# A change to a kernel

A Trainium2 kernel in raw Bass. Each change is traced through the code before it is run; then its result is given, and at the end why.

## The inputs

From the reference program:

~~~python
D_MODEL = 1024
BATCH = 1
SEQ = 256
DEPTH = 2
D_FF = 2816
FFN_RES_SCALE = 0.5
RMS_EPS = 1e-6
PLE_DIM = 256
QBLK = 128
A_HEADS = 8
A_KV_HEADS = 2
A_GROUP = A_HEADS // A_KV_HEADS
A_HEAD_DIM = 64
WINDOW = 128
B_HEADS = 8
B_Q_LORA = 256
B_KV_LORA = 128
B_NOPE_DIM = 64
B_ROPE_DIM = 32
B_V_DIM = 64
ROPE_THETA = 10000.0
C_HEADS = 16
C_HEAD_DIM = 64
FORGET_BIAS_CENTER = 3.0
N_EVEN = (DEPTH + 1) // 2
N_ODD = DEPTH // 2
EVEN_IN_SPLITS = (A_HEADS * A_HEAD_DIM, A_KV_HEADS * A_HEAD_DIM, A_KV_HEADS * A_HEAD_DIM, B_Q_LORA, B_KV_LORA, B_ROPE_DIM)
EVEN_IN_DIM = A_HEADS * A_HEAD_DIM + 2 * A_KV_HEADS * A_HEAD_DIM + B_Q_LORA + B_KV_LORA + B_ROPE_DIM
EVEN_MIX_DIM = A_HEADS * A_HEAD_DIM + B_HEADS * B_V_DIM
ODD_MIX_DIM = C_HEADS * C_HEAD_DIM
ODD_IN_DIM = 3 * ODD_MIX_DIM + C_HEADS
DEPTH_2 = 1
N_MEM = 256
EPS = 1e-6
NEG = -1e30
MOBA_HEADS = 8
MOBA_HD = 64
MOBA_WIDTH = MOBA_HEADS * MOBA_HD
MOBA_BLOCK = 256
MOBA_TOPK = 3
Q_CHUNK = 128
GMLP_GROUPS = 8
def setup_inputs(seed=0):
    out = dict(first_inputs(seed))
    for name, value in second_inputs(seed + 1).items():
        if name != "x":
            out[name + "_2"] = value
    return out
def setup_inputs(seed=0):
    import zlib
    import numpy as np
    out = dict(_drawn_inputs(seed))
    spreads = {}
    factors = {'ple_norm': 2.811,
     'ev_sinks': 3.7,
     'ev_cq_norm': 4.412,
     'ev_ckv_norm': 3.123,
     'norm_mix_g_2': 4.866,
     'gmlp_norm_g_2': 8.0,
     'norm_xa_g_2': 8.0,
     'norm_mem_g_2': 8.0,
     'norm_ffn_g_2': 30.88,
     'final_g_2': 31.968}
    for name, (base, spread) in spreads.items():
        noise = np.random.default_rng([zlib.crc32(name.encode()), seed]).standard_normal(out[name].shape)
        drawn = base * np.exp(spread * noise) if base else spread * noise
        out[name] = __import__('jax').numpy.asarray(drawn.astype(out[name].dtype))
    for name, factor in factors.items():
        out[name] = (out[name] * factor).astype(out[name].dtype)
    return out
~~~

## The kernel

This version passes the check below. Parts that the changes do not touch are left out, as marked.

~~~python
from contextlib import ExitStack
import concourse.bass as bass
from concourse import mybir
import numpy as np
F32 = mybir.dt.float32
F32R = mybir.dt.float32r
U32 = mybir.dt.uint32
BF16 = mybir.dt.bfloat16
ACT = mybir.ActivationFunctionType
ALU = mybir.AluOpType
AX = mybir.AxisListType.X
P = 128
T, D = 256, 1024
NT, KC = T // P, D // P
BLK, UB = 512, 4
# ... lines 16 to 18 left out
EPS = 1e-6
# ... lines 20 to 26 left out
HEADS_P, NKEYS, TOPK = 8, 128, 16
NEG = -1e30
WHOLE_ROWS, PART_COLS = 4, 4
N_CAND = WHOLE_ROWS * TOPK + (TOPK - WHOLE_ROWS) * PART_COLS
OCT = 8
# ... lines 32 to 37 stand in the diff
    ffn = NFC * 3
    plan = []
    for l in range(DEPTH):
        plan.append((f"ffa{l}", ffn))
        if l == 0:
            plan += [("ev_in", 6), ("uq", 1), ("ukv", 1), ("ev_out", units(D, D))]
        else:
            plan += [("od_in", units(D, 3 * D)), ("od_out", units(D, D))]
# ... lines 46 to 50 left out
N_UNITS = sum(n for _, n in stream_plan())
# ... lines 52 to 57 left out
GAINS, N_GAINS = columns(
    [(f"{n}{l}", KC) for l in range(DEPTH) for n in ("ffa", "mix", "ffb", "ple")]
    + [("cq", QLORA // P), ("ckv", 1), ("mix2", KC), ("xa", KC), ("mem", KC), ("ffn", KC), ("final", KC), ("bs", G_GRP)])
CONSTS, N_CONSTS = columns(
# ... lines 62 to 86 left out
class Signal:
    def __init__(self, sem):
        self.sem, self.count, self.value, self.counted = sem, 0, {}, False
    def mark(self, *name):
        self.count += 1
        self.value[name] = self.count
        return self.sem, 1
    def also(self, *name):
        self.value[name] = self.count
    def __getitem__(self, name):
        name = name if isinstance(name, tuple) else (name,)
        return self.sem, self.value[name] if self.counted else 0
# ... lines 99 to 104 left out
def build(nc, a, stop=None):
    with ExitStack() as ctx:
        def sb(name, cols, dt=F32):
            return ctx.enter_context(nc.sbuf_tensor(name, [P] + list(cols), dt))
        def sem(name):
            return ctx.enter_context(nc.semaphore(name))
        pe_done, act_done = Signal(sem("pe_done")), Signal(sem("act_done"))
# ... lines 112 to 118 stand in the diff
        mem_loaded, keys_loaded, final_g_loaded = sem("mem_loaded"), sem("keys_loaded"), sem("final_g_loaded")
        out_stored = sem("out_stored")
        chunk_parked, table_parked = [sem(f"chunk_parked{i}") for i in range(3)], [sem(f"table_parked{i}") for i in range(3)]
        chunk_read, table_loaded = [sem(f"chunk_read{i}") for i in range(4)], [sem(f"table_loaded{i}") for i in range(3)]
        raw = sb("raw", [RING, UB, BLK])
        w_hi, w_lo = sb("w_hi", [RING, UB, BLK], F32R), sb("w_lo", [RING, UB, BLK], F32R)
        h = sb("h", [NT, D])
        x_hi, x_lo = sb("x_hi", [KC, T], F32R), sb("x_lo", [KC, T], F32R)
        a_hi, a_lo = sb("a_hi", [EC, T], F32R), sb("a_lo", [EC, T], F32R)
        mid = sb("mid", [NT, BLK])
        gated = sb("gated", [EC, T])
        gains, consts = sb("gains_sb", [N_GAINS]), sb("consts_sb", [N_CONSTS])
        small = sb("small", [128])
# ... lines 132 to 136 left out
        bank = [ctx.enter_context(nc.psum_tensor(f"bank{b}", [P, BLK], F32)) for b in range(8)]
        ACC, GU, TR = (0, 1, 2, 3), (4, 5), (6, 7)
# ... lines 139 to 146 left out
        def const(name):
            at, n = CONSTS[name]
            return consts[:, at:at + n]
        def gain(name, k):
            return gains[:, GAINS[name][0] + k:GAINS[name][0] + k + 1]
        def rstd(t, col=0):
            return small[:, col + 4 + t:col + 5 + t]
        def h_tile(t):
            return h[:, t, :]
        def h_chunk(t, k):
            return h[:, t, k * P:(k + 1) * P]
        def trig(name, half, heads):
            tab = const(name).rearrange("p (t c f) -> p t c f", t=NT, c=2)
            return [tab[:, :, c, :].unsqueeze(2).broadcast_to([P, NT, heads, half]) for c in range(2)]
# ... lines 161 to 166 stand in the diff
        for name, n in stream_plan():
            first[name] = at
            at += n
        stored = list(range(N_UNITS))
        for l in range(DEPTH):
            p0 = first[f"ple_proj{l}"]
            stored[p0:p0 + 5] = [p0 + 4] + list(range(p0, p0 + 4))
        def load_unit(sp, u):
            if u >= RING:
                sp.wait_ge(*dve_done["w_lo", u - RING])
            size = P * UB * BLK
            sp.dma_start(raw[:, u % RING, :, :].rearrange("p b n -> p (b n)"),
                         a["w"][stored[u] * size:(stored[u] + 1) * size].rearrange("(p n) -> p n", p=P)).then_inc(unit_loaded[u % RING], 16)
        def split_hi(act, u):
            if u < N_UNITS:
                act.wait_ge(unit_loaded[u % RING], 16 * (u // RING + 1))
                if u >= RING:
                    act.wait_ge(*pe_done["used", u - RING])
                act.activation(w_hi[:, u % RING, :, :], raw[:, u % RING, :, :], ACT.Copy).then_inc(*act_done.mark("w_hi", u))
        def split_lo(e, u):
            if u < N_UNITS:
# ... lines 188 to 193 stand in the diff
            return u % RING
        def product(pe, out, s, b, width, hi, lo, start, stop):
            pe.matmul(out, hi, w_hi[:, s, b, 0:width], start=start, stop=False)
            pe.matmul(out, hi, w_lo[:, s, b, 0:width], start=False, stop=False)
            return pe.matmul(out, lo, w_hi[:, s, b, 0:width], start=False, stop=stop)
        def transpose_to(pe, out, src):
            return pe.transpose(out, src, ident[0:src.shape[0], 0:src.shape[0]])
        def wait_h(e, prev, half):
            if prev is None:
                e.wait_ge(x_loaded[half], 16)
            else:
                e.wait_ge(*dve_done["h", prev, half])
        def tensor_lift(pe, key, src, k0, chunks, b):
# ... lines 207 to 210 left out
            last.then_inc(*pe_done.mark("lift", key, k0))
        def scalar_lift(act, key, k0, chunks, b, gain_of, hi):
            act.wait_ge(*pe_done["lift", key, k0])
            for k in range(k0, min(k0 + 2, chunks)):
                act.activation(hi[:, k, :], bank[b][:, (k - k0) * T:(k - k0 + 1) * T], ACT.Copy,
                               scale=gain_of(k) if gain_of else 1.0).then_inc(*act_done.mark("lift_hi", key, k))
            act_done.also("lift_hi", key, k0)
        def vector_lift(dve, key, k0, chunks, b, gain_of, hi, lo):
            dve.wait_ge(*act_done["lift_hi", key, k0])
            for k in range(k0, min(k0 + 2, chunks)):
                part = bank[b][:, (k - k0) * T:(k - k0 + 1) * T]
                if gain_of:
                    dve.scalar_tensor_tensor(lo[:, k, :], part, gain_of(k), f32(hi[:, k, :]), ALU.mult,
                                             ALU.subtract).then_inc(*dve_done.mark("lift_lo", key, k))
                else:
                    dve.tensor_tensor(lo[:, k, :], part, f32(hi[:, k, :]),
                                      ALU.subtract).then_inc(*dve_done.mark("lift_lo", key, k))
            dve_done.also("lift_lo", key, k0)
        def wait_lift(pe, key, k):
# ... lines 230 to 235 stand in the diff
                    act.wait_ge(*act_done["square", key, t - 1])
                act.activation(junk[:, 0:width], src(t), ACT.Square,
                               accum_out=small[:, col + t:col + t + 1]).then_inc(*act_done.mark("square", key, t))
        def vector_mean(dve, key, width, col):
            dve.wait_ge(*act_done["square", key, 1])
            dve.tensor_scalar(small[:, col + 2:col + 4], small[:, col:col + 2], 1.0 / width, EPS,
                              ALU.mult, ALU.add).then_inc(*dve_done.mark("mean", key))
        def pool_root(pool, key, col):
            pool.wait_ge(*dve_done["mean", key])
            pool.tensor_tensor(small[:, col + 4:col + 6], small[:, col + 2:col + 4], const("power"),
                               ALU.pow).then_inc(*pool_done.mark("rstd", key))
        def tensor_normed(pe, key, prev, part, banks=(6, 7, 2, 3)):
# ... lines 248 to 263 stand in the diff
        def x_at(first=0):
            return (lambda k: x_hi[:, first + k, :]), (lambda k: x_lo[:, first + k, :])
        def a_at(first=0):
            return (lambda k: a_hi[:, first + k, :]), (lambda k: a_lo[:, first + k, :])
        def mixed_at():
            return ((lambda k: a_hi[:, k, :] if k < 4 else x_hi[:, k, :]),
                    (lambda k: a_lo[:, k, :] if k < 4 else x_lo[:, k, :]))
        def tensor_unit(pe, u, operand, chunks, ks, pair, width, base=0, ready=None, between=None, name=None):
            hi, lo = operand
            s = u % RING
            for t in range(NT):
# ... lines 275 to 281 left out
                last.then_inc(*pe_done.mark("unit", u, t))
# ... lines 283 to 302 left out
        def vector_to_h(dve, stage, n):
            pair = ((4, 5), (0, 1))[n]
            for t in range(NT):
                dve.wait_ge(*pe_done["block", stage, n, t])
                cols = h[:, t, n * BLK:(n + 1) * BLK]
                dve.tensor_tensor(cols, bank[pair[t]][:, :], cols, ALU.add).then_inc(*dve_done.mark("h", stage, n, t))
            dve_done.also("h", stage, n)
        def ffn_up(n, c):
            return first[n] + (2 * c if c < 2 else 3 * c - 2)
        def ffn_down(n, c):
# ... lines 313 to 319 stand in the diff
                    if i == 0 and t == 1 and between:
                        between()
                    for k in range(UB):
                        kk = i * UB + k
                        if ready and t == 0:
                            ready(kk)
                        last = product(pe, bank[GU[t]][:, :], s, k, BLK, x_hi[:, kk, t * P:(t + 1) * P],
                                       x_lo[:, kk, t * P:(t + 1) * P], kk == 0, kk == KC - 1)
                    last.then_inc(*pe_done.mark("unit", u + i, t))
# ... lines 329 to 345 left out
        def tensor_back(pe, key, c):
# ... lines 347 to 350 left out
                for t in range(NT):
                    at = f * T + t * P
                    last = transpose_to(pe, bank[TR[b]][:, at:at + P], mid[:, t, b * FC + f * P:b * FC + (f + 1) * P])
# ... lines 354 to 360 stand in the diff
                    pe.wait_ge(*dve_done["mid", n, c - 1, t])
                tensor_up(pe, n, c, ffn_up(n, c), free=free, meanwhile=lambda c=c: tensor_back(pe, n, c - 1))
                if c >= 2:
# ... lines 364 to 366 left out
                    pe_done.also("used", ffn_down(n, c - 2))
# ... lines 368 to 377 left out
        def scalar_ffn(act, n, prev, hand):
            def silu(c):
                for t in range(NT):
                    act.wait_ge(*pe_done["up", n, c, t])
                    act.activation(gated[:, 2 * (c % 2) + t, :], bank[GU[t]][:, 0:FC], ACT.Silu,
                                   scale=rstd(t)).then_inc(*act_done.mark("silu", n, c, t))
            def hi(c):
                b = c % 2
# ... lines 386 to 393 stand in the diff
                split_hi(act, ffn_up(n, c) + LEAD)
                split_hi(act, ffn_up(n, c) + 1 + LEAD)
                hi(c - 1)
# ... lines 397 to 403 left out
        def vector_ffn(dve, n, prev, hand):
            def both(c):
                if c >= 2:
                    dve.wait_ge(*pe_done["back", n, c - 2])
                for t in range(NT):
                    dve.wait_ge(*act_done["silu", n, c, t])
                    dve.scalar_tensor_tensor(mid[:, t, c % 2 * FC:(c % 2 + 1) * FC], bank[GU[t]][:, FC:2 * FC], rstd(t),
                                             gated[:, 2 * (c % 2) + t, :], ALU.mult,
                                             ALU.mult).then_inc(*dve_done.mark("mid", n, c, t))
            def lo(c):
                b = c % 2
                dve.wait_ge(*act_done["a_hi", n, c])
# ... lines 416 to 423 stand in the diff
                split_lo(dve, ffn_up(n, c) + LEAD)
                split_lo(dve, ffn_up(n, c) + 1 + LEAD)
# ... lines 426 to 435 left out
        def vector_acc_to_h(dve, stage, key, c, scale, half):
            dve.wait_ge(*pe_done["down", key, c, half])
            for t in range(NT):
                cols = h[:, t, half * BLK:(half + 1) * BLK]
                dve.scalar_tensor_tensor(cols, bank[2 * t + half][:, :], scale, cols, ALU.mult,
                                         ALU.add).then_inc(*dve_done.mark("h", stage, half, t))
            dve_done.also("h", stage, half)
# ... lines 443 to 461 left out
        def scalar_ple_start(act, l, prev):
            act.wait_ge(p_loaded, 16 * (l + 1))
            act.wait_ge(*pe_done["used", ffn_down(f"ffb{l}", NFC - 2)])
            act.activation(a_hi[:, 2:4, :], ple_in, ACT.Copy).then_inc(*act_done.mark("ple_a_hi", l))
            scalar_normed(act, f"ple{l}", 0, f"ple{l}", prev, PLE_BANKS)
        def scalar_ple(act, l, prev, hand):
            key, g0, p0 = f"ple{l}", first[f"ple_gate{l}"], first[f"ple_proj{l}"]
            def gate(n):
                for t in range(NT):
                    act.wait_ge(*pe_done["block", key, n, t])
                    act.activation(ple_gate[:, t, n * BLK:(n + 1) * BLK], bank[GATE_BANKS[n][t]][:, :], ACT.Sigmoid,
                                   scale=rstd(t)).then_inc(*act_done.mark("ple_gate", l, n, t))
# ... lines 474 to 482 left out
        def vector_ple_start(dve, l):
            dve.wait_ge(*act_done["ple_a_hi", l])
            dve.tensor_tensor(a_lo[:, 2:4, :], ple_in, f32(a_hi[:, 2:4, :]),
                              ALU.subtract).then_inc(*dve_done.mark("ple_a_lo", l))
            vector_normed(dve, f"ple{l}", 0, f"ple{l}", PLE_BANKS)
        def vector_ple(dve, l, hand):
            key, g0, p0 = f"ple{l}", first[f"ple_gate{l}"], first[f"ple_proj{l}"]
            def adds(n):
                for t in range(NT):
                    cols = slice(n * BLK, (n + 1) * BLK)
                    dve.wait_ge(*act_done["ple_gate", l, n, t])
                    dve.wait_ge(*pe_done["block", key, "proj", n, t])
                    dve.tensor_tensor(ple_gate[:, t, cols], bank[PROJ_BANKS[n][t]][:, :], ple_gate[:, t, cols],
                                      ALU.mult).then_inc(*dve_done.mark("ple_gated", l, n, t))
                    dve.wait_ge(*dve_done["ple_gated", l, n, t])
                    dve.tensor_tensor(h[:, t, cols], h[:, t, cols], ple_gate[:, t, cols],
                                      ALU.add).then_inc(*dve_done.mark("h", key, n, t))
# ... lines 500 to 513 left out
        def tensor_turn(pe, key, src, rows, i, m, b, free=()):
# ... lines 515 to 547 left out
        class Attention:
# ... lines 549 to 563 left out
            def outs(self, r):
                rn, rh = self.steps[r]
                for i, c in enumerate((rh, rh + 1) if self.wide else (rh // 2,)):
                    cols = slice(rn * P, (rn + 1) * P)
# ... lines 568 to 625 left out
            def vector_step(self, dve, s):
# ... lines 627 to 662 left out
                if self.at(s - 1):
                    r, m = s - 1, len(self.keys(self.steps[s - 1][0])) * P
                    dve.wait_ge(*dve_done["inverse", key, r])
                    for j in range(2):
                        cols = self.ex[:, r % 3, j * m:(j + 1) * m]
# ... lines 668 to 710 left out
        def tensor_even(pe, prev, hand):
# ... lines 712 to 746 left out
            for s in range(att_a.n_steps):
# ... lines 748 to 751 left out
                if s < 8:
                    src, name, i, b, _, _ = turn_latent(s)
# ... lines 754 to 793 left out
        def scalar_even(act, prev, hand):
# ... lines 795 to 822 left out
            for s in range(att_a.n_steps):
                att_a.scalar_step(act, s)
                if s < 8 and s % 2 == 0:
                    _, name, i, b, scale, dst = turn_latent(s)
# ... lines 827 to 830 left out
        def vector_even(dve, hand):
# ... lines 832 to 873 left out
            for s in range(att_a.n_steps):
                att_a.vector_step(dve, s)
                if s < 8 and s % 2:
                    _, name, i, b, scale, dst = turn_latent(s)
# ... lines 878 to 887 left out
        WC, SC = DC + 2, DC ** -0.5
# ... lines 889 to 903 left out
        def turn_c(half, j):
            i = 2 * (j % 4)
            src, name, scale, dst = ((q_in, f"qc{half}", SC, qt_c), (k_in, f"kc{half}", 1.0, kt_c))[j // 4]
            return (lambda t, x: src[:, t, 8 * half + x, :]), name, i, j % 4, scale, dst[:, 8 * half:8 * half + 8, :]
        def tensor_turn_c(pe, half):
# ... lines 909 to 911 left out
            for j in range(8):
                src, name, i, b, _, _ = turn_c(half, j)
# ... lines 914 to 916 left out
        def tensor_odd(pe, prev, hand):
            o0 = first["od_in"]
            def unit(i):
# ... lines 920 to 976 left out
        def scalar_odd(act, prev, hand):
# ... lines 978 to 995 left out
            for half in range(2):
                for j in range(0, 8, 2):
                    _, name, i, b, scale, dst = turn_c(half, j)
# ... lines 999 to 1006 left out
        def vector_odd(dve, hand):
# ... lines 1008 to 1041 left out
            for half in range(2):
                for j in range(1, 8, 2):
                    _, name, i, b, scale, dst = turn_c(half, j)
# ... lines 1045 to 1114 left out
        def tensor_moba(pe, prev, hand):
            m0, mo, gm, kv, o2 = (first[n] for n in ("in2", "moba", "gmlp", "xkv", "out2"))
            def unit(i):
# ... lines 1118 to 1129 left out
            for j in range(4):
                src, name, i, _, _ = turn_m(j)
# ... lines 1132 to 1204 left out
        def scalar_moba(act, prev, hand):
# ... lines 1206 to 1227 left out
            for j in (0, 2):
                _, name, i, scale, places = turn_m(j)
# ... lines 1230 to 1268 left out
        def vector_moba(dve, hand):
# ... lines 1270 to 1298 left out
            for j in (1, 3):
                _, name, i, scale, places = turn_m(j)
# ... lines 1301 to 1381 left out
        def tensor_cross(pe, prev, hand):
            q0 = first["xq"]
# ... lines 1384 to 1404 left out
        def scalar_cross(act, prev, hand):
            q0 = first["xq"]
# ... lines 1407 to 1418 left out
        def vector_cross(dve, hand):
            q0 = first["xq"]
# ... lines 1421 to 1431 left out
        N_CHUNKS, N_OCT = NKEYS // EC, T // OCT
        Q_UNITS, UPS = 2 * N_BLK, 2 * (N_BLK + N_CHUNKS)
        N_SLOTS = UPS + 2 * N_CHUNKS
        PIECE = 16
        N_PIECES, N_TABLES, N_STAGES, N_READS = NKEYS // PIECE, 3, 3, 4
# ... lines 1437 to 1459 left out
        second_hi = (a_hi[:, :, :], x_hi[:, 0:EC, :], x_hi[:, EC:KC, :])
        second_lo = (a_lo[:, :, :], x_lo[:, 0:EC, :], x_lo[:, EC:KC, :])
# ... lines 1462 to 1464 left out
        q0 = first["peer_q"]
# ... lines 1466 to 1478 left out
                tensor_turn(pe, ("peer", n), lambda t, i: qn[:, t, (PER * n + i) * P:(PER * n + i + 1) * P], P, 2 * step, 2,
                            step, free)
# ... lines 1481 to 1499 left out
        def vector_eight(dve, key, lists, second):
            cols = slice(8, 16) if second else slice(0, 8)
# ... lines 1502 to 1583 left out
        def vector_thirds(dve):
# ... lines 1585 to 1589 left out
            dve.tensor_tensor(routed[:, 4, :], rest, routed[:, 3, :], ALU.subtract).then_inc(*dve_done.mark("rest", 3))
        def scalar_by_rank(act, side):
            act.wait_ge(*dve_done["routed", "where"])
            act.activation(by_rank[side], keys_of[:, :, side, :].unsqueeze(3).broadcast_to([P, n_pairs, TOPK, TOPK]),
                           ACT.Copy).then_inc(*act_done.mark("routed", "ranked", side))
# ... lines 1595 to 1602 left out
        def vector_hot(dve, o):
            slot = o % N_STAGES
            def token_cols(row):
                cols = routed[:, row, o * OCT:(o + 1) * OCT].rearrange("p (o t) -> p o t", t=2)
# ... lines 1607 to 1620 left out
        def tensor_scatter(pe, o):
            slot, banks = o % N_STAGES, ((0, 1), (2, 3))[o % 2]
# ... lines 1623 to 1630 left out
        def scalar_table(act, o):
# ... lines 1632 to 1634 left out
            for i in range(2):
                act.activation(oct_table[:, o % N_STAGES, :, 4 * i:4 * i + 4, :].rearrange("p q t j -> p t q j"),
                               bank[((0, 1), (2, 3))[o % 2][i]][:, :].rearrange("p (t q j) -> p t q j", t=4, q=N_PIECES),
                               ACT.Copy).then_inc(*act_done.mark("table", o))
        def park_table(sp, o):
            sp.wait_ge(*act_done["table", o])
# ... lines 1641 to 1643 left out
        def load_table(sp, piece):
            if piece < N_TABLES:
                for i in range(N_STAGES):
                    sp.wait_ge(table_parked[i], 16 * len(range(i, N_OCT, N_STAGES)))
            else:
                sp.wait_ge(*dve_done["weighed", (piece - N_TABLES + 1) * (PIECE // EC) - 1, 1])
# ... lines 1650 to 1653 left out
        def down_slot(c):
            return UPS + 2 * c
        def evacuate(act, n):
            for t in range(NT):
                act.wait_ge(*pe_done["block", "wide", n, t])
                psum = bank[PAIRS_P[n % 2][t]][:, :]
                if n < N_BLK:
                    act.activation(qn[:, t, n * BLK:(n + 1) * BLK], psum, ACT.Copy,
                                   scale=rstd(t)).then_inc(*act_done.mark("evacuated", n, t))
                else:
# ... lines 1664 to 1666 left out
                    act.activation(stages[c % N_STAGES][:, t, :], psum, ACT.Gelu_apprx_tanh,
                                   scale=rstd(t)).then_inc(*act_done.mark("evacuated", n, t))
        def park_chunk(sp, c):
            sp.wait_ge(*act_done["evacuated", N_BLK + c, 1])
            sp.dma_start(parked_a[c], stages[c % N_STAGES]).then_inc(chunk_parked[c % N_STAGES], 16)
        def read_chunk(sp, c):
            sp.wait_ge(chunk_parked[c % N_STAGES], 16 * (c // N_STAGES + 1))
            if c >= N_READS:
                sp.wait_ge(*pe_done["back", "peer", c - N_READS, 1])
            sp.dma_start(read[:, c % N_READS, :, :], parked_a[c]).then_inc(chunk_read[c % N_READS], 16)
        def back_banks(c):
            return PAIRS_P[(c - 1) % 2] if c else (0, 1)
        def tensor_chunk_back(pe, c):
            pe.wait_ge(chunk_read[c % N_READS], 16 * (c // N_READS + 1))
            if c in (1, 2):
                pe.wait_ge(*act_done["evacuated", N_BLK + N_CHUNKS - 3 + c, 1])
            elif c > 2:
                pe.wait_ge(*dve_done["weighed", c - 2, 1])
            for b in range(2):
# ... lines 1686 to 1689 left out
                last.then_inc(*pe_done.mark("back", "peer", c, b))
        def vector_weigh(dve, c):
            j, piece = c * EC % PIECE, c * EC // PIECE
            dve.wait_ge(table_loaded[piece % N_TABLES], 16 * (piece // N_TABLES + 1))
            if c:
                dve.wait_ge(*act_done["second_hi", c - 1])
                dve.wait_ge(*dve_done["second_lo", c - 1])
            for b in range(2):
                dve.wait_ge(*pe_done["back", "peer", c, b])
                dve.tensor_tensor(gated[:, 2 * b:2 * b + 2, :],
                                  bank[back_banks(c)[b]][:, :].rearrange("p (f t) -> p f t", f=2),
                                  tables[:, piece % N_TABLES, :, j + 2 * b:j + 2 * b + 2].rearrange("p t j -> p j t"),
                                  ALU.mult).then_inc(*dve_done.mark("weighed", c, b))
        def scalar_second(act, c):
            for b in range(2):
                act.wait_ge(*dve_done["weighed", c, b])
                act.activation(second_hi[c % 3][:, 2 * b:2 * b + 2, :], gated[:, 2 * b:2 * b + 2, :],
                               ACT.Copy).then_inc(*act_done.mark("second_hi_part", c, b))
            act_done.also("second_hi", c)
        def vector_second(dve, c):
            for b in range(2):
                dve.wait_ge(*act_done["second_hi_part", c, b])
# ... lines 1712 to 1717 stand in the diff
            if i == 0:
                pe.wait_ge(*act_done["second_hi", c])
                pe.wait_ge(*dve_done["second_lo", c])
            if c == 0 and i == 0:
                pe.wait_ge(*dve_done["weighed", 0, 1])
            for half in range(2):
                for f in (2 * i, 2 * i + 1):
                    for t in range(NT):
                        last = product(pe, bank[2 * t + half][:, :], s, 2 * (f - 2 * i) + half, BLK,
                                       second_hi[c % 3][:, f, t * P:(t + 1) * P], second_lo[c % 3][:, f, t * P:(t + 1) * P],
                                       c == 0 and f == 0, c == N_CHUNKS - 1 and f == EC - 1)
                last.then_inc(*pe_done.mark("down", "peer", c, half))
            pe_done.also("used", u)
        def tensor_peer(pe, prev):
# ... lines 1732 to 1737 stand in the diff
                n, k0 = s // 2, UB * (s % 2)
                take(pe, q0 + s)
                if n >= 2 and not k0:
                    pe.wait_ge(*act_done["evacuated", n - 2, 1])
                tensor_unit(pe, q0 + s, x_at(), KC, range(k0, k0 + UB), PAIRS_P[n % 2], BLK,
# ... lines 1743 to 1753 left out
        def scalar_peer(act, prev):
            for s in range(N_SLOTS):
# ... lines 1756 to 1769 left out
                if s == 32:
                    act.wait_ge(*pe_done["routed", "expv"])
                    act.activation(routed[:, 2, :], bank[0][:, 0:T], ACT.Copy).then_inc(*act_done.mark("routed", "weight"))
                if s == 37:
                    act.wait_ge(*pe_done["routed", "col_i"])
                    act.activation(routed[:, 0:2, :].rearrange("p a b -> p (a b)"), bank[1][:, :],
                                   ACT.Copy).then_inc(*act_done.mark("routed", "at"))
# ... lines 1777 to 1780 left out
        def vector_peer(dve):
            for s in range(N_SLOTS):
                if s == 1:
                    dve.tensor_copy(iota_rep[:, :, :], const("iota").unsqueeze(2).broadcast_to([P, NKEYS, 2])).then_inc(
# ... lines 1785 to 1807 left out
                late = s >= UPS - 2 and s % 2 == 0 and s < UPS - 2 + 2 * N_CHUNKS
                if late:
                    vector_weigh(dve, (s - UPS + 2) // 2)
                split_lo(dve, q0 + s + LEAD)
                if s == 0:
# ... lines 1813 to 1820 stand in the diff
            pool_root(pool, "ffn", 0)
            for i in (1, 2):
                pool.wait_ge(chunk_parked[i], 16 * len(range(i, N_CHUNKS, N_STAGES)))
            pool.dma_start(final_row, a["final_g"].partition_broadcast(P)).then_inc(final_g_loaded, 16)
        def sync_peer(sp):
            for s in range(N_SLOTS):
                if q0 + s + LEAD + RING < N_UNITS:
                    load_unit(sp, q0 + s + LEAD + RING)
                if s % 2 == 0 and 2 * N_BLK + 2 <= s <= UPS:
                    park_chunk(sp, s // 2 - 1 - N_BLK)
                for o in octs_of(s - 2):
                    park_table(sp, o)
                if s >= UPS - 8 and s % 8 == 0 and (s - UPS + 8) // 8 < N_PIECES:
                    load_table(sp, (s - UPS + 8) // 8)
# ... lines 1835 to 1843 stand in the diff
            tensor_ffn(pe, "ffb0", "mix0", lambda: tensor_normed(pe, "ple0", "ffb0", 0, PLE_BANKS))
            tensor_ple(pe, 0, "ffb0", lambda: tensor_normed(pe, "ffa1", "ple0", 0))
            tensor_ffn(pe, "ffa1", "ple0", lambda: tensor_normed(pe, "mix1", "ffa1", 0, MIX1_BANKS))
            tensor_odd(pe, "ffa1", lambda: tensor_normed(pe, "ffb1", "mix1", 0))
            tensor_ffn(pe, "ffb1", "mix1", lambda: tensor_normed(pe, "ple1", "ffb1", 0, PLE_BANKS))
            tensor_ple(pe, 1, "ffb1", lambda: tensor_moba_lift(pe, "ple1", 0))
            tensor_moba(pe, "ple1", lambda: tensor_cross_start(pe, "out2"))
            tensor_cross(pe, "out2", lambda: tensor_normed(pe, "ffn", "cross", 0))
# ... lines 1852 to 1860 stand in the diff
            scalar_ple(act, 0, "ffb0", lambda: scalar_normed(act, "ffa1", 0, "ffa1", "ple0"))
            scalar_ffn(act, "ffa1", "ple0", lambda: scalar_normed(act, "mix1", 0, "mix1", "ffa1", MIX1_BANKS))
            scalar_odd(act, "ffa1", lambda: scalar_normed(act, "ffb1", 0, "ffb1", "mix1"))
            scalar_ffn(act, "ffb1", "mix1", lambda: scalar_ple_start(act, 1, "ffb1"))
            scalar_ple(act, 1, "ffb1", lambda: scalar_moba_lift(act, 0))
# ... lines 1866 to 1878 stand in the diff
            vector_ffn(dve, "ffb0", "mix0", lambda: vector_ple_start(dve, 0))
            vector_ple(dve, 0, lambda: vector_normed(dve, "ffa1", 0, "ffa1"))
            vector_ffn(dve, "ffa1", "ple0", lambda: vector_normed(dve, "mix1", 0, "mix1", MIX1_BANKS))
            vector_odd(dve, lambda: vector_normed(dve, "ffb1", 0, "ffb1"))
            vector_ffn(dve, "ffb1", "mix1", lambda: vector_ple_start(dve, 1))
            vector_ple(dve, 1, lambda: vector_moba_lift(dve, 0))
# ... lines 1885 to 1898 stand in the diff
            pool_even(pool)
            pool_root(pool, "mix0", 0)
            pool_root(pool, "cq", 8)
            pool_root(pool, "ckv", 16)
            pool_root(pool, "ffb0", 0)
            pool_ple(pool, 0)
            pool_root(pool, "ffa1", 0)
            pool_odd(pool)
            pool_root(pool, "mix1", 0)
            pool_root(pool, "ffb1", 0)
            pool_ple(pool, 1)
# ... lines 1910 to 1931 stand in the diff
            signal.count, signal.counted = 0, True
        block = ctx.enter_context(nc.Block())
# ... lines 1934 to 1960 left out
def lay_out(x):
# ... lines 1962 to 1982 left out
    gains = [None] * len(GAINS)
    cols = {"cq": x["ev_cq_norm"][0], "ckv": x["ev_ckv_norm"][0], "mix2": x["norm_mix_g_2"][0],
# ... lines 1985 to 1989 left out
    gains = np.concatenate([cols[n].reshape(-1, P).T for n in GAINS], 1)
# ... lines 1991 to 2009 left out
~~~

## The check

Each version is built for the chip and then run in the instruction-level simulator with its race detector on. The run must end, and the outputs must be finite and agree with the reference within bounds. A version can fail by a data race, a semaphore race, a deadlock, NaN or inf, wrong values, a read of memory that it has not written, or a refusal by the build. The simulator fills memory that was never written with NaN and refuses most reads of bytes that still belong to an earlier tile.

## Change 1, to the kernel above

~~~diff
--- before.py
+++ after.py
@@ -32,6 +32,7 @@
 EC = 4
 RING = 3
 LEAD = 2
+WARM = 10
 def units(k, n, width=BLK):
     return -(-(k // P) * -(-n // width) // UB)
 def stream_plan():
@@ -112,7 +113,8 @@
         dve_done, pool_done = Signal(sem("dve_done")), Signal(sem("pool_done"))
         unit_loaded = [sem(f"unit_loaded{i}") for i in range(RING)]
         consts_loaded, more_consts_loaded, gains_loaded = sem("consts_loaded"), sem("more_consts_loaded"), sem("gains_loaded")
-        x_loaded = [sem(f"x_loaded{i}") for i in range(2)]
+        x_loaded, x_begun = [sem(f"x_loaded{i}") for i in range(2)], sem("x_begun")
+        chunk_loaded = [[sem(f"chunk_loaded{u}_{b}") for b in range(UB - 1)] + [unit_loaded[u]] for u in range(2)]
         alibi_loaded, sinks_loaded, p_loaded = sem("alibi_loaded"), sem("sinks_loaded"), sem("p_loaded")
         wf_loaded, bf_loaded, gmlp_w_loaded = sem("wf_loaded"), sem("bf_loaded"), sem("gmlp_w_loaded")
         gmlp_g_loaded, between_loaded = sem("gmlp_g_loaded"), sem("between_loaded")
@@ -161,6 +163,7 @@
         def f32(ap):
             return ap.bitcast(F32)
         ident = const("ident")
+        last_gained = gated[:, 2:4, :].rearrange("p a b -> p (a b)")
         junk = gated[:, :, :].rearrange("p a b -> p (a b)")
         n_soon = CONSTS["trig_b"][0]
         first, at = {}, 0
@@ -188,6 +191,22 @@
                 e.wait_ge(*act_done["w_hi", u])
                 e.tensor_tensor(w_lo[:, u % RING, :, :], raw[:, u % RING, :, :], f32(w_hi[:, u % RING, :, :]),
                                 ALU.subtract).then_inc(*dve_done.mark("w_lo", u))
+        def load_by_chunks(sp, u):
+            size = P * UB * BLK
+            unit = a["w"][stored[u] * size:(stored[u] + 1) * size].rearrange("(p b n) -> p b n", p=P, b=UB)
+            for b in range(UB):
+                sp.dma_start(raw[:, u, b, :], unit[:, b, :]).then_inc(chunk_loaded[u][b], 16)
+        def split_hi_chunk(act, u, b):
+            act.wait_ge(chunk_loaded[u][b], 16)
+            act.activation(w_hi[:, u, b, :], raw[:, u, b, :], ACT.Copy).then_inc(*act_done.mark("w_hi", u, b))
+            if b == UB - 1:
+                act_done.also("w_hi", u)
+        def split_lo_chunk(dve, u, b):
+            dve.wait_ge(*act_done["w_hi", u, b])
+            dve.tensor_tensor(w_lo[:, u, b, :], raw[:, u, b, :], f32(w_hi[:, u, b, :]),
+                              ALU.subtract).then_inc(*dve_done.mark("w_lo", u, b))
+            if b == UB - 1:
+                dve_done.also("w_lo", u)
         def take(pe, u):
             pe.wait_ge(*act_done["w_hi", u])
             pe.wait_ge(*dve_done["w_lo", u])
@@ -230,6 +249,33 @@
             if k % 2 == 0:
                 pe.wait_ge(*act_done["lift_hi", key, k])
                 pe.wait_ge(*dve_done["lift_lo", key, k])
+        def first_lift(k):
+            return bank[(6, 7, 0, 1)[k]][:, 0:T]
+        def tensor_first(pe):
+            for k in range(UB):
+                if k % 2 == 0:
+                    pe.wait_ge((x_begun, x_loaded[0])[k // 2], 16)
+                for t in range(NT):
+                    last = transpose_to(pe, first_lift(k)[:, t * P:(t + 1) * P], h_chunk(t, k))
+                last.then_inc(*pe_done.mark("lift", "ffa0", k))
+        def scalar_first(act):
+            for k in range(UB):
+                act.wait_ge(*pe_done["lift", "ffa0", k])
+                act.activation(x_hi[:, k, :], first_lift(k), ACT.Copy,
+                               scale=gain("ffa0", k)).then_inc(*act_done.mark("lift_hi", "ffa0", k))
+                split_hi_chunk(act, 0, k)
+        def vector_first(dve):
+            for k in range(UB):
+                dve.wait_ge(*act_done["lift_hi", "ffa0", k])
+                dve.scalar_tensor_tensor(x_lo[:, k, :], first_lift(k), gain("ffa0", k), f32(x_hi[:, k, :]), ALU.mult,
+                                         ALU.subtract).then_inc(*dve_done.mark("lift_lo", "ffa0", k))
+                split_lo_chunk(dve, 0, k)
+        def wait_first(pe, k):
+            if k < UB or k % 2 == 0:
+                pe.wait_ge(*act_done["lift_hi", "ffa0", k])
+                pe.wait_ge(*dve_done["lift_lo", "ffa0", k])
+            pe.wait_ge(*act_done["w_hi", k // UB, k % UB])
+            pe.wait_ge(*dve_done["w_lo", k // UB, k % UB])
         def scalar_squares(act, key, src, width, col):
             for t in range(NT):
                 if t:
@@ -248,16 +294,20 @@
             wait_h(pe, prev, part)
             for i in (0, 1):
                 tensor_lift(pe, key, h_chunk, 4 * part + 2 * i, KC, banks[2 * part + i])
-        def scalar_normed(act, key, part, name, prev, banks=(6, 7, 2, 3)):
+        def scalar_normed(act, key, part, name, prev, banks=(6, 7, 2, 3), meanwhile=None):
             for i in (0, 1):
                 scalar_lift(act, key, 4 * part + 2 * i, KC, banks[2 * part + i], lambda k: gain(name, k), x_hi)
+            if meanwhile:
+                meanwhile()
             if part:
                 wait_h(act, prev, 1)
                 scalar_squares(act, key, h_tile, D, 0)
                 act.wait_ge(*pool_done["rstd", key])
-        def vector_normed(dve, key, part, name, banks=(6, 7, 2, 3)):
+        def vector_normed(dve, key, part, name, banks=(6, 7, 2, 3), meanwhile=None):
             for i in (0, 1):
                 vector_lift(dve, key, 4 * part + 2 * i, KC, banks[2 * part + i], lambda k: gain(name, k), x_hi, x_lo)
+            if meanwhile:
+                meanwhile()
             if part:
                 vector_mean(dve, key, D, 0)
                 dve.wait_ge(*pool_done["rstd", key])
@@ -313,7 +363,7 @@
             return first[n] + (3 * c + 6 if c < NFC - 2 else 2 * NFC + c)
         def tensor_up(pe, key, c, u, between=None, ready=None, meanwhile=None, free=None):
             for i in range(2):
-                s = take(pe, u + i)
+                s = u + i if u + i < 2 else take(pe, u + i)
                 for t in range(NT):
                     if i == 0 and free:
                         free(t)
@@ -354,7 +404,7 @@
             last.then_inc(*pe_done.mark("back", key, c))
         def tensor_ffn(pe, n, prev, hand):
             def ready(k):
-                wait_lift(pe, n, k)
+                (wait_first(pe, k) if n == "ffa0" else wait_lift(pe, n, k))
             tensor_up(pe, n, 0, ffn_up(n, 0), lambda: tensor_normed(pe, n, prev, 1), ready)
             for c in range(1, NFC):
                 def free(t, c=c):
@@ -386,8 +436,11 @@
                 act.wait_ge(*pe_done["back", n, c])
                 act.activation(a_hi[:, 2 * b:2 * b + 2, :].rearrange("p f t -> p (f t)"), bank[TR[b]][:, :],
                                ACT.Copy).then_inc(*act_done.mark("a_hi", n, c))
-            split_hi(act, ffn_up(n, 0) + LEAD)
-            scalar_normed(act, n, 1, n, prev)
+            if n != "ffa0":
+                split_hi(act, ffn_up(n, 0) + LEAD)
+            scalar_normed(act, n, 1, n, prev, meanwhile=(lambda: [split_hi_chunk(act, 1, b) for b in range(UB)]) if n == "ffa0" else None)
+            if n == "ffa0":
+                split_hi(act, LEAD)
             split_hi(act, ffn_up(n, 0) + 1 + LEAD)
             silu(0)
             for c in range(1, NFC):
@@ -416,8 +469,11 @@
                 to = a_lo[:, 2 * b:2 * b + 2, :].rearrange("p f t -> p (f t)")
                 dve.tensor_tensor(to, bank[TR[b]][:, :], f32(a_hi[:, 2 * b:2 * b + 2, :].rearrange("p f t -> p (f t)")),
                                   ALU.subtract).then_inc(*dve_done.mark("a_lo", n, c))
-            split_lo(dve, ffn_up(n, 0) + LEAD)
-            vector_normed(dve, n, 1, n)
+            if n != "ffa0":
+                split_lo(dve, ffn_up(n, 0) + LEAD)
+            vector_normed(dve, n, 1, n, meanwhile=(lambda: [split_lo_chunk(dve, 1, b) for b in range(UB)]) if n == "ffa0" else None)
+            if n == "ffa0":
+                split_lo(dve, LEAD)
             split_lo(dve, ffn_up(n, 0) + 1 + LEAD)
             both(0)
             for c in range(1, NFC):
@@ -1712,6 +1768,19 @@
                 dve.tensor_tensor(second_lo[c % 3][:, 2 * b:2 * b + 2, :], gated[:, 2 * b:2 * b + 2, :],
                                   f32(second_hi[c % 3][:, 2 * b:2 * b + 2, :]),
                                   ALU.subtract).then_inc(*dve_done.mark("second_lo", c))
+        def tensor_last(pe):
+            c, u = N_CHUNKS - 1, q0 + down_slot(N_CHUNKS - 1)
+            take(pe, u)
+            pe.wait_ge(*act_done["second_hi", c])
+            pe.wait_ge(*dve_done["second_lo", c])
+            take(pe, u + 1)
+            for t in range(NT):
+                for half in range(2):
+                    for f in range(EC):
+                        last = product(pe, bank[2 * t + half][:, :], (u + f // 2) % RING, 2 * (f % 2) + half, BLK,
+                                       second_hi[c % 3][:, f, t * P:(t + 1) * P], second_lo[c % 3][:, f, t * P:(t + 1) * P],
+                                       False, f == EC - 1)
+                    last.then_inc(*pe_done.mark("last", t, half))
         def tensor_second(pe, c, i):
             u = q0 + down_slot(c) + i
             s = take(pe, u)
@@ -1732,6 +1801,9 @@
             for s in range(N_SLOTS):
                 if s >= UPS - 2 and s % 2 == 0 and s < UPS - 2 + 2 * N_CHUNKS:
                     tensor_chunk_back(pe, (s - UPS + 2) // 2)
+                if s == N_SLOTS - 2:
+                    tensor_last(pe)
+                    break
                 if s >= UPS:
                     tensor_second(pe, (s - UPS) // 2, s % 2)
                     continue
@@ -1813,8 +1885,6 @@
                     vector_normed(dve, "ffn", 1, "ffn")
                 if late:
                     vector_second(dve, (s - UPS + 2) // 2)
-            vector_acc_to_h(dve, "peer", "peer", N_CHUNKS - 1, 1.0, 0)
-            vector_acc_to_h(dve, "peer", "peer", N_CHUNKS - 1, 1.0, 1)
         def pool_peer(pool):
             pool.wait_ge(*dve_done["o_lo", "X", 3])
             pool.dma_start(keys, a["subkeys"]).then_inc(keys_loaded, 16)
@@ -1835,9 +1905,61 @@
                 if s >= UPS - 7 and s % 2 == 1 and (s - UPS + 7) // 2 < N_CHUNKS:
                     read_chunk(sp, (s - UPS + 7) // 2)
         final_row = one_i[:, 0:D]
+        def out_cols(half):
+            return slice(half * BLK, (half + 1) * BLK)
+        def scalar_out(act):
+            for t in range(NT):
+                for half in range(2):
+                    act.wait_ge(*dve_done["h", "peer", half, t])
+                    if t or half:
+                        act.wait_ge(*act_done["last_square"])
+                    act.activation(junk[:, 0:BLK], h[:, t, out_cols(half)], ACT.Square,
+                                   accum_out=small[:, 24 + 2 * t + half:25 + 2 * t + half]).then_inc(*act_done.mark("last_square"))
+                    act_done.also("last_square", t, half)
+            act.wait_ge(*pool_done["last_rstd", 1])
+            act.wait_ge(*dve_done["last_gained"])
+            act.activation(h[:, 1, out_cols(0)], last_gained, ACT.Copy,
+                           scale=small[:, 33:34]).then_inc(*act_done.mark("out", 1, 0))
+        def vector_out(dve):
+            for t in range(NT):
+                for half in range(2):
+                    dve.wait_ge(*pe_done["last", t, half])
+                    cols = h[:, t, out_cols(half)]
+                    dve.tensor_tensor(cols, bank[2 * t + half][:, :], cols,
+                                      ALU.add).then_inc(*dve_done.mark("h", "peer", half, t))
+                    if t and not half:
+                        dve.wait_ge(*dve_done["h", "peer", 0, 1])
+                        dve.tensor_tensor(last_gained, cols, final_row[:, out_cols(0)],
+                                          ALU.mult).then_inc(*dve_done.mark("last_gained"))
+                dve.wait_ge(*act_done["last_square", t, 0])
+                dve.tensor_scalar(small[:, 28 + t:29 + t], small[:, 24 + 2 * t:25 + 2 * t], 1.0 / D, EPS, ALU.mult,
+                                  ALU.add).then_inc(*dve_done.mark("last_begun", t))
+                dve.wait_ge(*dve_done["last_begun", t])
+                dve.wait_ge(*act_done["last_square", t, 1])
+                dve.scalar_tensor_tensor(small[:, 30 + t:31 + t], small[:, 25 + 2 * t:26 + 2 * t], 1.0 / D, small[:, 28 + t:29 + t],
+                                         ALU.mult, ALU.add).then_inc(*dve_done.mark("last_mean", t))
+                dve.wait_ge(final_g_loaded, 16)
+                dve.wait_ge(*pool_done["last_rstd", t])
+                for half in range(t, 2):
+                    dve.scalar_tensor_tensor(h[:, t, out_cols(half)], h[:, t, out_cols(half)], small[:, 32 + t:33 + t],
+                                             final_row[:, out_cols(half)], ALU.mult,
+                                             ALU.mult).then_inc(*dve_done.mark("out", t, half))
+        def pool_out(pool):
+            for t in range(NT):
+                pool.wait_ge(*dve_done["last_mean", t])
+                pool.tensor_tensor(small[:, 32 + t:33 + t], small[:, 30 + t:31 + t], const("power")[:, t:t + 1],
+                                   ALU.pow).then_inc(*pool_done.mark("last_rstd", t))
+        def sync_out(sp):
+            for t, c0, c1, made in ((0, 0, D, dve_done["out", 0, 1]), (1, 0, BLK, act_done["out", 1, 0]),
+                                    (1, BLK, D, dve_done["out", 1, 1])):
+                sp.wait_ge(*made)
+                sp.dma_start(a["out"][t * P:(t + 1) * P, c0:c1], h[:, t, c0:c1]).then_inc(out_stored, 16)
+            sp.wait_ge(out_stored, 48)
         def tensor_program(pe):
             pe.wait_ge(consts_loaded, 16)
-            tensor_normed(pe, "ffa0", None, 0)
+            for _ in range(WARM):
+                transpose_to(pe, bank[GU[1]][:, 0:P], ident)
+            tensor_first(pe)
             tensor_ffn(pe, "ffa0", None, lambda: tensor_normed(pe, "mix0", "ffa0", 0))
             pe.wait_ge(more_consts_loaded, 16)
             tensor_even(pe, "ffa0", lambda: tensor_normed(pe, "ffb0", "mix0", 0))
@@ -1852,9 +1974,8 @@
             tensor_peer(pe, "cross")
         def scalar_program(act):
             act.wait_ge(gains_loaded, 16)
-            scalar_normed(act, "ffa0", 0, "ffa0", None)
-            split_hi(act, 0)
-            split_hi(act, 1)
+            act.activation(small[:, 80:81], gains[:, 0:1], ACT.Copy)
+            scalar_first(act)
             scalar_ffn(act, "ffa0", None, lambda: scalar_normed(act, "mix0", 0, "mix0", "ffa0"))
             scalar_even(act, "ffa0", lambda: scalar_normed(act, "ffb0", 0, "ffb0", "mix0"))
             scalar_ffn(act, "ffb0", "mix0", lambda: scalar_ple_start(act, 0, "ffb0"))
@@ -1866,13 +1987,10 @@
             scalar_moba(act, "ple1", lambda: scalar_cross_start(act, "out2"))
             scalar_cross(act, "out2", lambda: scalar_normed(act, "ffn", 0, "ffn", "cross"))
             scalar_peer(act, "cross")
-            act.wait_ge(*dve_done["h", "peer", 1])
-            scalar_squares(act, "final2", h_tile, D, 0)
+            scalar_out(act)
         def vector_program(dve):
             dve.wait_ge(gains_loaded, 16)
-            vector_normed(dve, "ffa0", 0, "ffa0")
-            split_lo(dve, 0)
-            split_lo(dve, 1)
+            vector_first(dve)
             vector_ffn(dve, "ffa0", None, lambda: vector_normed(dve, "mix0", 0, "mix0"))
             dve.wait_ge(more_consts_loaded, 16)
             vector_even(dve, lambda: vector_normed(dve, "ffb0", 0, "ffb0"))
@@ -1885,14 +2003,7 @@
             vector_moba(dve, lambda: vector_cross_start(dve))
             vector_cross(dve, lambda: vector_normed(dve, "ffn", 0, "ffn"))
             vector_peer(dve)
-            vector_mean(dve, "final2", D, 0)
-            dve.wait_ge(*pool_done["rstd", "final2"])
-            dve.wait_ge(final_g_loaded, 16)
-            for half in range(2):
-                for t in range(NT):
-                    cols = slice(half * BLK, (half + 1) * BLK)
-                    dve.scalar_tensor_tensor(h[:, t, cols], h[:, t, cols], rstd(t), final_row[:, cols], ALU.mult,
-                                             ALU.mult).then_inc(*dve_done.mark("out"))
+            vector_out(dve)
         def pool_program(pool):
             pool.wait_ge(consts_loaded, 16)
             pool_root(pool, "ffa0", 0)
@@ -1910,22 +2021,22 @@
             pool_moba(pool)
             pool_root(pool, "xa", 0)
             pool_peer(pool)
-            pool_root(pool, "final2", 0)
+            pool_out(pool)
         def sync_program(sp):
             sp.dma_start(consts[:, 0:n_soon], a["consts"][:, 0:n_soon]).then_inc(consts_loaded, 16)
-            for i in range(2):
-                cols = slice(i * BLK, (i + 1) * BLK)
-                sp.dma_start(h[:, :, cols], a["x"][:, cols].rearrange("(t p) d -> p t d", p=P)).then_inc(x_loaded[i], 16)
             sp.dma_start(gains[:, :], a["gains"]).then_inc(gains_loaded, 16)
-            load_unit(sp, 0)
-            load_unit(sp, 1)
+            def load_x(c0, c1, loaded):
+                sp.dma_start(h[:, :, c0:c1], a["x"][:, c0:c1].rearrange("(t p) d -> p t d", p=P)).then_inc(loaded, 16)
+            load_x(0, T, x_begun)
+            load_x(T, BLK, x_loaded[0])
+            load_by_chunks(sp, 0)
+            load_x(BLK, D, x_loaded[1])
+            load_by_chunks(sp, 1)
             sp.dma_start(consts[:, n_soon:], a["consts"][:, n_soon:]).then_inc(more_consts_loaded, 16)
             for u in range(2, q0 + LEAD + RING):
                 load_unit(sp, u)
             sync_peer(sp)
-            sp.wait_ge(*dve_done["out"])
-            sp.dma_start(a["out"].rearrange("(t p) d -> p t d", p=P), h[:, :, :]).then_inc(out_stored, 16)
-            sp.wait_ge(out_stored, 16)
+            sync_out(sp)
         for program in (tensor_program, scalar_program, vector_program, pool_program, sync_program):
             program(Rehearsal())
         for signal in (pe_done, act_done, dve_done, pool_done):
~~~

### Trace

1. Hunks in order:
- `WARM = 10`.
- Semaphores `x_begun` and `chunk_loaded` (three new per unit, plus `unit_loaded[u]`, u = 0, 1).
- `last_gained` aliases `gated[:, 2:4, :]`.
- Chunk load and split helpers work on `raw`, `w_hi`, `w_lo` slots 0 and 1.
- `first_lift` uses banks 6, 7, 0, 1.
- `meanwhile` hooks are added in the normed helpers.
- `tensor_up` skips `take` for units 0 and 1, and `ready` uses `wait_first`.
- `scalar_ffn` and `vector_ffn` reorder their splits for "ffa0".
- `tensor_last` replaces the last two slots of `tensor_peer`, with banks 0-3.
- The two `vector_acc_to_h` calls at the end of `vector_peer` go.
- New ending functions use `small` columns 24-33, `junk`, `last_gained` and `h`.
- The programs are rewired; the x load becomes three DMAs and the store three.

2. Loads. `load_x(0, T, x_begun)` fills columns 0-255, `load_x(T, BLK, x_loaded[0])` 256-511, and `load_x(BLK, D, x_loaded[1])` 512-1023. `tensor_first` waits on `x_begun` at k=0 and `x_loaded[0]` at k=2, so chunks 0, 1 and 2, 3 are covered. Does the Square over all of `h_tile` see every piece? ACT waits directly only on `x_loaded[1]`, but its earlier wait on `("lift","ffa0",3)` follows PE's waits on the other two. Ordered.

3. Chunk semaphores. Unit u is viewed as `(p b n)` with sizes 128, 4, 512, the same layout as the old `(p n)` into `p (b n)`. Each chunk b of 0-2 has its own semaphore, waited at 16; chunk 3 raises `unit_loaded[u]` to 16. Could `split_hi(3)`, waiting on `unit_loaded[0]` at 32, be met wrongly? Unit 3's DMA waits on `dve_done["w_lo", 0]`, which `also` sets only after chunk 3 was split, so the first 16 had fully arrived. Two DMAs are never in flight on that semaphore, so one cannot fill the other's count, the case that the Trainium skill's DMA page warns of. `unit_loaded[1]` behaves alike with unit 4.

4. Start on the engines. PE does ten transposes of `ident` into bank 5, columns 0-127, after `consts_loaded`. Nobody reads them, and the first product in bank `GU[1]` has `kk == 0` as its start, so it overwrites. ACT's dummy copy writes `small[:, 80:81]` from `gains` after `gains_loaded`. It carries no increment; ACT is strict FIFO, and no printed line reads that column.

5. `tensor_first`: k=0 writes bank 6, k=1 bank 7, k=2 bank 0, k=3 bank 1, each read by ACT after its own "lift" mark, then by DVE after "lift_hi". PE moves to another bank each time, so no bank collision. `tensor_normed` part 1 uses `banks[2]` and `banks[3]`, which are 2 and 3. Are banks 0 and 1 free before the down products start there? `wait_first` for k=0..3 waits on "lift_lo" for each k, so both reads are done before unit 0 finishes. Banks 6 and 7 close with the same lines.

6. `wait_first` for k=4 waits on "lift_hi" and "lift_lo" 4, which `also` moved to cover chunk 5; k=6 covers 7. It also waits on `w_hi[k // 4, k % 4]` and `w_lo` for every k: (0,0) to (0,3), then (1,0) to (1,3). This replaces the skipped `take`, and `s = u + i` equals u % 3 for 0 and 1. At t=1 the waits have already passed on the same queue.

7. Is there a cycle at the start? PE needs lift k and split (0,k), which ACT and DVE give in `scalar_first` and `vector_first`. PE then runs `between`, producing lifts 4 and 6. ACT lifts 4-7, then splits (1,0)-(1,3), then squares; DVE does the matching part, then mean. `meanwhile` stands before the waits on pool, and nothing there needs PE past its lifts. `split_hi(2)` has no "used" wait since 2 < RING; `split_hi(3)` waits on unit 0's use, already independent of it. The "used" marks for units 0 and 1 lie in left-out lines. No cycle appears.

8. `tensor_last`. N_CHUNKS = 32, so c=31 and u is slot UPS+62, which is N_SLOTS-2. `tensor_chunk_back` runs for s < UPS+62, so it has finished before the break. The weight index `2 * (f % 2) + half` at slot `(u + f // 2) % RING` equals the old `2 * (f - 2 * i) + half`. Start is False, stop True at f=3. All twelve matmuls of a bank precede its "last" mark. Two `take` calls need unit u+1, split at slot N_SLOTS-3 after use of slot N_SLOTS-4, which PE has already passed.

9. PE marks that disappear: ("used") for the last two units and ("down","peer",31,half). `split_hi` asks for u - RING, at most N_UNITS-4 if peer is the last plan entry. The removed `vector_acc_to_h` calls were the printed readers of the latter. `vector_out` waits on "last" instead and reads bank 2t+half while PE writes later banks. Clear.

10. `gated` reuse. ACT's `junk[:, 0:BLK]` covers `gated[:, 0:2]`; `last_gained` covers 2:4, disjoint. The last earlier readers are second_hi and second_lo of chunk 31. PE waits on both before "last", DVE waits on "last", ACT waits on ("h","peer",0,0). Each repeated junk write waits on `act_done["last_square"]`; in the counted pass `mark` has just refreshed that value, so it names the preceding square.

11. Ending arithmetic. For t=0, squares go to columns 24, 25; t=1 to 26, 27. Column 28+t = sq0/D + EPS, 30+t adds sq1/D, and pool writes 32+t using `power[:, t:t+1]`, legal since "power" spans two columns. ACT uses 33 for t=1. Every producer is waited for, including DVE's own `last_begun` wait that the Trainium skill's VectorE page demands for a same-engine read of a fresh statistic.

12. Is `final_row` read too early by `last_gained`? That happens at t=1, after the t=0 pass executed `dve.wait_ge(final_g_loaded, 16)`. The read of `cols` there has its own wait on ("h","peer",0,1).

13. In-place h. DVE writes h[0] after pool's `last_rstd`, which follows both squares. ACT writes h[1, 0:512] after `last_gained` and after `last_rstd` 1, hence after its square and DVE's reads. DVE's t=1 loop covers only half 1. Sync waits on out(0,1), which follows out(0,0) in DVE order, on ACT's out(1,0) and on out(1,1); one final wait at 48 for three DMAs is exact.

14. Deadlock at the end: DVE t=0 needs ACT squares (0,0) and (0,1) and pool 0, none needing t=1. ACT's square (1,0) waits on DVE's t=1 add, reached afterwards. ACT's last copy needs pool 1, fed by squares it already issued. The chain is acyclic.

15. No fault was found. The riskiest new access is `last_gained` written over `gated` and scaled into h by ACT, closed by `act.wait_ge(*dve_done["last_gained"])` together with the "last" waits. Remaining doubt lies in left-out users of `small` columns 24-33 and 80 and left-out waits on removed marks. The forecast is a pass.

Verdict before the run: it passes the check (chance of passing: 87 in 100).

### Result

The version passed the check. It also gave the right result on a Trainium2 chip.

## Why change 1 passed

A near version failed with a data race:

~~~text
PsumBankConflict: PSUM bank conflict (core 0): Activation READ(bank6) and the earlier PE WRITE(bank6) both use PSUM bank 6, partitions 0-31, and nothing orders them: the earlier instruction is PE instruction #14 and engine Activation is only synchronized with PE instructions through #12.
Prior Instruction I-67 :  PE Matmult out=[dt.float32@bank6_set+384:[[512, 128], [1, 128]]] in=[dt.float32@consts_sb_set:[[1346, 128], [1, 128]], dt.float32@h_set+1152:[[2048, 128], [1, 128]]] start_tensor_calc=True stop_tensor_calc=True is_transpose=True tile_size=(128, 128) tile_position=(0, 0)  update:S[pe_done]++1
[cut]
~~~

From that version to this one:

~~~diff
--- before.py
+++ after.py
@@ -250,4 +250,6 @@
                 pe.wait_ge(*act_done["lift_hi", key, k])
                 pe.wait_ge(*dve_done["lift_lo", key, k])
+        def first_lift(k):
+            return bank[(6, 7, 0, 1)[k]][:, 0:T]
         def tensor_first(pe):
             for k in range(UB):
@@ -255,8 +257,6 @@
                     pe.wait_ge((x_begun, x_loaded[0])[k // 2], 16)
                 for t in range(NT):
-                    last = transpose_to(pe, bank[6 + k // 2][:, k % 2 * T + t * P:k % 2 * T + (t + 1) * P], h_chunk(t, k))
+                    last = transpose_to(pe, first_lift(k)[:, t * P:(t + 1) * P], h_chunk(t, k))
                 last.then_inc(*pe_done.mark("lift", "ffa0", k))
-        def first_lift(k):
-            return bank[6 + k // 2][:, k % 2 * T:(k % 2 + 1) * T]
         def scalar_first(act):
             for k in range(UB):
~~~

The easiest place to break is the start. ACT now reads each chunk as soon as its two transposes are done, while PE carries on with the next chunk. The line that keeps this right is `return bank[(6, 7, 0, 1)[k]][:, 0:T]`: each chunk has its own bank, and both transposes of a chunk precede `pe_done.mark("lift", "ffa0", k)`, on which ACT waits.

The near version used `bank[6 + k // 2]`, so chunks 0 and 1 shared bank 6. In its message PE #14 writes `bank6_set+384` from `h_set+1152`, which is k=1, t=1 (256+128 and 1024+128). ACT is synchronized through #12, which is ten warm transposes plus two for chunk 0. So ACT's read is very likely the chunk-0 copy; the cut message does not show that instruction. The columns are disjoint, yet the skill's PSUM page makes bank × quadrant the unit of collision, and the message agrees.

In the earlier kernel `scalar_lift` waited on one mark, `("lift", key, k0)`, before reading a two-chunk bank. Banks 0 and 1 are released before later use by the `wait_first` waits on "lift_hi" and "lift_lo" for every k below `UB`.

The trace in hindsight. Step 5 decided it: one bank per chunk, with ACT's and DVE's reads done before banks 0 and 1 are reused. Step 15 ranked `last_gained` as the riskiest access, while the near version's fault sat in the banks that step 5 had closed. Step 7 rested on "used" marks in left-out lines, and step 15 left open unseen users of `small` columns 24-33 and 80 and unseen waits on removed marks. The simulator pass settles these for the simulator, and the right result on the chip shows no harm in that run.

To carry over. When a change lets a reader start after each piece instead of after a whole PSUM bank, check that the next piece's matmul or transpose writes go to another bank (or at least another quadrant) or wait for that reader, since disjoint columns of one bank × quadrant can still collide when nothing orders them.
